# A change to a kernel

A Trainium2 kernel in raw Bass. Each change is traced through the code before it is run; then its result is given, and at the end why.

## The inputs

From the reference program:

~~~python
D_MODEL = 1024
BATCH = 1
SEQ = 256
DEPTH = 2
N_GROUPS = 4
GROUP_HEADS = 4
GROUP_WIDTH = D_MODEL // N_GROUPS
HEAD_DIM = GROUP_WIDTH // GROUP_HEADS
MIX_WIDTH = N_GROUPS * GROUP_WIDTH
CONV_WIDTH = 3
RWKV_DECAY_RANK = 64
RWKV_ICLR_RANK = 64
RWKV_GATE_RANK = 128
RWKV_GN_EPS = 64e-5
RET_CHUNK = 128
MLA_Q_RANK = 384
MLA_KV_RANK = 128
MLA_NOPE = 64
MLA_ROPE = 32
MLA_V = 64
ATTN_BLOCK = 128
D_FF = 2816
ROPE_BASE = 10000.0
NORM_EPS = 1e-6
MAX_POS_OFFSET = 4096
IN_SPLITS = (
    GROUP_WIDTH, GROUP_WIDTH, GROUP_WIDTH,
    GROUP_WIDTH, GROUP_WIDTH, GROUP_WIDTH,
    RWKV_DECAY_RANK, RWKV_DECAY_RANK,
    RWKV_ICLR_RANK, RWKV_ICLR_RANK,
    RWKV_GATE_RANK,
    GROUP_WIDTH, GROUP_WIDTH, GROUP_WIDTH, GROUP_WIDTH,
    MLA_Q_RANK, MLA_KV_RANK + MLA_ROPE,
)
IN_WIDTH = sum(IN_SPLITS)
N_MIXERS = 2
N_POOL_LAYERS = (DEPTH + 1) // 2
N_DN_LAYERS = DEPTH // 2
RMS_EPS = 1e-6
POOL_WINDOWS = (2, 4, 8, 16)
POOL_GROUPS = len(POOL_WINDOWS)
DN_CONV = 4
def setup_inputs(seed=0):
    out = dict(first_inputs(seed))
    for name, value in second_inputs(seed + 1).items():
        if name != "x":
            out[name + "_2"] = value
    return out
def setup_inputs(seed=0):
    import zlib
    import numpy as np
    out = dict(_drawn_inputs(seed))
    spreads = {}
    factors = {'rwkv_w2_f': 22.199,
     'rwkv_w2_b': 8.0,
     'rwkv_a2_b': 2.682,
     'rwkv_k_k': 87.629,
     'rwkv_lnx_b': 5.166,
     'ret_gn_g': 3.316,
     'mla_q_a_norm': 8.0,
     'mla_kv_a_norm': 4.969,
     'moe_router_b_2': 5.485,
     'rwkv_k_a': 2.718,
     'rwkv_lnx_g': 2.687}
    for name, (base, spread) in spreads.items():
        noise = np.random.default_rng([zlib.crc32(name.encode()), seed]).standard_normal(out[name].shape)
        drawn = base * np.exp(spread * noise) if base else spread * noise
        out[name] = __import__('jax').numpy.asarray(drawn.astype(out[name].dtype))
    for name, factor in factors.items():
        out[name] = (out[name] * factor).astype(out[name].dtype)
    return out
~~~

## The kernel

This version passes the check below. Parts that the changes do not touch are left out, as marked.

~~~python
from contextlib import ExitStack
import numpy as np
import concourse.bass as bass
from concourse import mybir
F32 = mybir.dt.float32
F32R = mybir.dt.float32r
BF16 = mybir.dt.bfloat16
I32 = mybir.dt.int32
U32 = mybir.dt.uint32
ALU = mybir.AluOpType
ACT = mybir.ActivationFunctionType
AX = mybir.AxisListType
P = 128
D = 1024
C = D // P
S = 256
# ... lines 17 to 19 left out
EF = 3584
GW = 256
FG = FF // GW
EG = EF // GW
E = 8
IN_W = 3488
# ... lines 26 to 31 stand in the diff
              ("rwkv_w0_b", 2), ("rwkv_a0_f", 2), ("rwkv_a0_b", 2), ("rwkv_k_k", 2), ("rwkv_k_a", 2),
              ("rwkv_r_k", 2), ("rwkv_lnx_g", 2), ("rwkv_lnx_b", 2), ("ret_gn_g", 2),
# ... lines 34 to 116 left out
    for g, width in enumerate((2, 4, 8, 16)):
# ... lines 118 to 138 left out
WORK = 10368
# ... lines 140 to 142 left out
def build(nc, a, out):
    with ExitStack() as ctx:
        def sb(name, shape, dt=F32):
            return ctx.enter_context(nc.sbuf_tensor(name, shape, dt))
        def sem(name):
            return ctx.enter_context(nc.semaphore(name))
# ... lines 149 to 151 left out
        raw = sb("raw", [P, RAW, TILE])
        whi = sb("whi", [P, SPLIT, TILE], F32R)
        wlo = sb("wlo", [P, SPLIT, TILE], F32R)
        xboth = sb("xboth", [P, C, 2, S], F32R)
        xhi, xlo = xboth[:, :, 0, :], xboth[:, :, 1, :]
        hhi = sb("hhi", [P, 2, 2, S], F32R)
        hlo = sb("hlo", [P, 2, 2, S], F32R)
        work = sb("work", [P, WORK])
        U = sb("U", [P, 32, S])
        rope = sb("rope", [P, 4, S])
# ... lines 162 to 173 left out
        ps = ctx.enter_context(nc.psum_tensor("ps", [P, 8, HALF], F32))
# ... lines 175 to 179 left out
        sil = work[:, 0:2 * 512].rearrange("p (a b) -> p a b", a=2)
        hid = work[:, 1024:1536]
# ... lines 182 to 188 stand in the diff
        hid_made = sem("hid_made")
        gate_summed = sem("gate_summed")
        gate_copied = sem("gate_copied")
        up_copied = sem("up_copied")
        hid_turned = sem("hid_turned")
        hid_hi = sem("hid_hi")
        go = {k: sem(f"go_{k}") for k in ("pe", "dve", "act")}
        items_ready = sem("items_ready")
        pool_in = sem("pool_in")
        x_loaded = [sem(f"x_loaded{t}") for t in range(TT)]
        consts_rest = sem("consts_rest")
        f = {k: sem(k) for k in FLAGS + SOLVE_FLAGS}
        staged = [sem(f"stage{i}") for i in range(max(len(LAYER_FLAGS), len(SECOND_FLAGS)))]
# ... lines 202 to 208 left out
        def take(eng, s, n=1):
            eng.wait_ge(s, n)
            eng.sem_clear(s)
# ... lines 212 to 214 left out
        def section_end_pool(pool):
            pool.wait_ge(f["arrived"], 3)
# ... lines 217 to 226 stand in the diff
            for i in range(2):
# ... lines 228 to 241 stand in the diff
            def step(g, m):
                load_tile(sp, m, cols(wg, row0, g * GW))
                load_tile(sp, m + 1, cols(wu, row0, g * GW))
                load_tile(sp, m + 2, cols(wd, frow0 + (g - 1) * GW, 0, D, 2))
            n += 2
            pairs = (groups - 1) // 2
# ... lines 248 to 252 left out
            load_tile(sp, n + 3 * (groups - 1), cols(wd, frow0 + (groups - 1) * GW, 0, D, 2))
# ... lines 254 to 266 stand in the diff
                    act.wait_ge(f["mean"], i - 1)
# ... lines 268 to 275 stand in the diff
                    act.sem_clear(f["transposed"])
                act.activation(xhi[:, c, :], turned_x(c, first), ACT.Copy, scale=gain(c)).then_inc(f["norm_hi"], 1)
        def mean_vector(dve, t):
            dve.wait_ge(f["sq_part"], 2 * t + 2)
            if t == TT - 1:
                dve.sem_clear(f["sq_part"])
            dve.tensor_scalar(tiny[:, 4 + t:5 + t], tiny[:, 2 * t:2 * t + 1], tiny[:, 2 * t + 1:2 * t + 2], EPS,
                              ALU.add, ALU.add).then_inc(f["mean"], 1)
        def rstd_vector(dve, t):
# ... lines 285 to 287 left out
            if t == TT - 1:
                dve.sem_clear(f["root"])
# ... lines 290 to 296 left out
        def norm_vector(dve, gain, first):
            scale_vector(dve)
            for c in range(C):
                dve.wait_ge(f["norm_hi"], c + 1)
                if c == C - 1:
                    dve.sem_clear(f["norm_hi"])
# ... lines 303 to 317 left out
        def enter_scalar(act, gain, order=PARTS, splits=None):
# ... lines 319 to 323 left out
            for s in range(2):
                act.wait_ge(f["transposed"], s + 1)
                if s == 1:
                    act.sem_clear(f["transposed"])
                for c in range(4 * s, 4 * s + 4):
                    act.activation(xhi[:, c, :], turned_x(c, FFN_BANK), ACT.Copy, scale=gain(c)).then_inc(f["norm_hi"], 1)
# ... lines 330 to 337 left out
        def enter_vector(dve, gain, splits=None):
            for c in range(C):
# ... lines 340 to 342 left out
                if c == C - 1:
                    dve.sem_clear(f["norm_hi"])
# ... lines 345 to 357 left out
        def enter_tensor(pe, order=PARTS):
# ... lines 359 to 364 left out
            first, second = [(0, c) for c in range(4)], [(1, c) for c in range(4)]
# ... lines 366 to 381 left out
        def row_tensor(pe):
            take(pe, f["scaled"])
            pe.sem_clear(f["x_part"])
# ... lines 385 to 394 left out
        def norm_tensor(pe, first):
            for t in range(TT):
                pe.wait_ge(f["scaled"], t + 1)
                if t == TT - 1:
                    pe.sem_clear(f["scaled"])
# ... lines 400 to 404 left out
        def wait_xt(pe, c):
            pe.wait_ge(f["xt_ready"], c + 1)
            if c == C - 1:
                pe.sem_clear(f["xt_ready"])
        FFN_BANK = 4
# ... lines 410 to 412 left out
        def refill_scalar(act, n):
# ... lines 414 to 420 stand in the diff
            take(pe, split_ready[n % SPLIT])
        def wide_fresh(pe, n, first_bank):
            take_split(pe, n)
# ... lines 424 to 449 left out
        def down(pe, n, hp, nt, last, banks=(0, 1, 2, 3), made="y_part", fresh=False, opened=lambda i: None):
# ... lines 451 to 466 left out
        def open_y(pe, banks):
            for b in range(banks):
                pe.matmul(ps[:, b, :], zero[:, 0:P], zero[:, :], start=True, stop=False,
                          skip_group_check=True)
        def ffn_steps(eng, n, groups, step):
            pairs = (groups - 1) // 2
# ... lines 473 to 496 left out
        def ffn_scalar(act, n, groups):
            def gate(m, q):
                take(act, tile_done[m % SPLIT])
                act.copy(two(sil[:, q, :]), two_parts(GATE_BANK)[1]).then_inc(gate_copied, 1)
# ... lines 501 to 503 left out
            def up(m):
                take(act, tile_done[m % SPLIT])
                act.copy(two(hid), two_parts(UP_BANK)[1]).then_inc(up_copied, 1)
# ... lines 507 to 517 left out
        def ffn_vector(dve, n, groups):
# ... lines 519 to 525 stand in the diff
                add_hi(sil[:, q, :], GATE_BANK)
                dve.drain()
                dve.tensor_tensor(two(sil[:, q, :]), two(sil[:, q, :]), bc(turn.rearrange("p t m -> p (t m)"), 2),
# ... lines 529 to 553 left out
        def add_y(dve, scale, after_first=lambda: None, mean_ahead=False):
            for i, (t, s) in enumerate(PARTS):
# ... lines 556 to 558 left out
                if i == len(PARTS) - 1:
                    dve.sem_clear(f["y_part"])
# ... lines 561 to 575 left out
        def start_tensor(pe):
            for i in range(SPLIT):
                pe.sem_inc(tile_done[i], 1)
            pe.wait_ge(f["consts"], 16)
        def start_vector(dve):
            for i in range(RAW):
                dve.sem_inc(raw_free[i], 1)
            dve.memset(zero[:, :], 0.0)
            for t in range(TT):
                dve.wait_ge(x_loaded[t], 16)
                for s in range(2):
                    dve.sem_inc(f["x_part"], 1)
# ... lines 588 to 611 left out
        def second_vec(name, first=0):
            at = DEPTH * NLV + SV[name] + first
            return lambda c: vec[:, at + c:at + c + 1]
# ... lines 615 to 654 left out
        def project_tile(pe, n, width, starts, token_major=(), fresh=False):
            take_split(pe, n)
            for b, (at, m) in enumerate(starts):
                bank = 2 * (n % SPLIT) + b
                for c in range(C):
                    if fresh and b == 0:
                        wait_xt(pe, c)
                    for k, (wp, part) in enumerate(PASSES):
                        xt = (xhi, xlo)[part]
                        wv = wp[:, n % SPLIT, c * width + at:c * width + at + m]
                        first, last = c == 0 and k == 0, c == C - 1 and k == 2
# ... lines 666 to 676 left out
        def project_scalar(act, n, total, dst, width=lambda j: TILE, ahead=lambda j: None):
            for j in range(-(-total // GW)):
# ... lines 679 to 681 left out
                act.copy(dst[:, 2 * j, :], ps[:, 2 * (m % SPLIT), 0:S])
                split_hi(act, m + SPLIT, width(j + SPLIT))
        def project_vector(dve, n, total, dst, rows=lambda j: slice(0, P), width=lambda j: TILE, ahead=lambda j: None):
# ... lines 685 to 694 stand in the diff
                    load_tile(sp, n + j, cols(w[name], row0(l) + 2 * j * P, 0, D, 2))
                return n + tiles
            def tensor(pe, n, l):
                for j in range(tiles):
                    down(pe, n + j, tuple([h[:, 2 * j + b, :] for b in range(2)] for h in (xhi, xlo)), TT,
                         j == tiles - 1, fresh=(j == 0))
                return n + tiles
            def scalar(act, n, l):
                early(act)
                for j in range(tiles - 1):
# ... lines 705 to 710 stand in the diff
                return n + tiles
            STREAM[part], TENSOR[part], VECTOR[part], SCALAR[part] = stream, tensor, vector, scalar
# ... lines 713 to 726 left out
        QD = 96
# ... lines 728 to 748 left out
        def mix_tile(pe, n, j, fresh):
            take_split(pe, n)
            width, bank_ = tile_width(j, IN_W), n % SPLIT
            for b, (at, m) in enumerate(in_starts(j)):
                for c in range(C):
                    if fresh and b == 0:
                        wait_xt(pe, c)
                    for k, (wp, part) in enumerate(PASSES):
                        xt = (xhi, xlo)[part]
                        first, last = c == 0 and k == 0, c == C - 1 and k == 2
# ... lines 759 to 935 left out
        def mla_norm_vector(dve):
# ... lines 937 to 939 left out
            for c in range(4):
                gain = layer_vec("mla_q_a_norm")(c) if c < 3 else layer_vec("mla_kv_a_norm")(0)
                st = dve.scalar_tensor_tensor(out=U[:, U_QA + c, :], in0=U[:, U_QA + c, :], scalar=gain,
# ... lines 943 to 1026 left out
            put_part(dve, 1, o)
            dve.drain().then_inc(f["ret_put"], 1)
# ... lines 1029 to 1035 stand in the diff
                    mla_norm_vector(dve)
                elif p == 6:
# ... lines 1038 to 1050 left out
                    ret_finish_vector(dve)
                elif p == 13:
# ... lines 1053 to 1059 stand in the diff
            o = halves_of(4, 1)
            dve.tensor_copy(xhi[:, 6:8, :], o)
            dve.drain()
            dve.tensor_tensor(xlo[:, 6:8, :], o, xhi[:, 6:8, :], ALU.subtract).then_inc(f["mla_put"], 1)
# ... lines 1064 to 1117 left out
        U_flat = U.rearrange("p b t -> p (b t)")
# ... lines 1119 to 1426 left out
        def rk_state_vector(dve, d, k):
            c = RANK[d][k]
            dve.wait_ge(f["rk_s"], 2 * (k - 1) + d + 1)
            for b in range(2):
                st = dve.scalar_tensor_tensor(out=rk_S[d][:, k - 1, b, :], in0=ps[:, H_BANK[d], (2 * (k - 1) + b) * 64:(2 * (k - 1) + b + 1) * 64],
# ... lines 1432 to 1447 left out
        def rk_vector(dve, n, l):
# ... lines 1449 to 1468 left out
            for b in range(2):
                st = dve.scalar_tensor_tensor(out=by_pair(rk_prod)[:, b, :], in0=U[:, U_R + b, :],
# ... lines 1471 to 1690 left out
        NH = 8
# ... lines 1692 to 1717 left out
        dn_out = work[:, 2048:4096].rearrange("p (h t) -> p h t", h=NH)
# ... lines 1719 to 1818 left out
        def dn_in_scalar(act, n, l):
# ... lines 1820 to 1832 left out
            for j in range(DN_TILES):
# ... lines 1834 to 1868 left out
                for b in range(2):
                    if j < DN_CONV:
                        tap = act.activation(dn_pre[j % 2][:, b, :], dn_bank(m, b), ACT.Copy,
                                             scale=second_vec("dn_conv_w_2")(72 + 2 * j + b))
# ... lines 1873 to 1879 left out
        def dn_in_vector(dve, n, l):
# ... lines 1881 to 1884 left out
            for j in range(DN_TILES):
# ... lines 1886 to 1938 left out
                if j < DN_CONV:
                    dve.wait_ge(f["dn_tap"], j + 1)
                    for k in (2, 1, 0):
                        for b in range(2):
                            st = 3 - k
                            dst = dn_pre[j % 2][:, b, st:S]
                            dve.scalar_tensor_tensor(out=dst, in0=dn_bank(m, b)[:, 0:S - st],
                                                     scalar=second_vec("dn_conv_w_2")(24 * k + 2 * j + b), in1=dst,
# ... lines 1947 to 1953 stand in the diff
            if round_:
# ... lines 1955 to 1959 left out
        def dn_core_tensor(pe):
# ... lines 1961 to 1979 left out
            def first(d):
# ... lines 1981 to 2002 left out
            def read_out(c, h, bank_):
                t, r = c // 2, HALVES[c % 2]
                dst = ps[:, bank_, h * 64:(h + 1) * 64]
# ... lines 2006 to 2035 left out
            for c in (1, 2):
# ... lines 2037 to 2040 left out
                for h in range(NH):
                    pe.matmul(quarter(first_bank, h), dn_kt[r, t, h, :], dn_U[r, t, h, :], start=False, stop=False,
                              skip_group_check=True)
# ... lines 2044 to 2078 left out
        def dn_core_scalar(act):
            def take_turned(round_, t, *pairs):
                act.wait_ge(f["dn_turned"], round_)
                for h in range(NH):
                    for dst, col in pairs:
                        st = act.activation(dst[:, t, h, :], ps[:, 6 + h // 4, (h % 4) * P:(h % 4 + 1) * P], ACT.Copy,
                                            scale=col[:, t, h:h + 1])
# ... lines 2086 to 2098 left out
            for c in (1, 2):
                act.wait_ge(f["dn_a"], c)
                act.copy(dn_A[:, c - 1], wide_two((6, 0)[c - 1])).then_inc(f["dn_as"], 1)
            for t in range(TT):
                act.wait_ge(f["dn_o"], t + 1)
                act.activation(dn_sq[:, t], wide_two((4, 2)[t]), ACT.Square).then_inc(f["dn_sqd"], 1)
            act.wait_ge(f["dn_om"], 2)
            act.activation(dn_ms, dn_tmp, ACT.Sqrt, bias=small("eps"), scale=1.0 / P).then_inc(f["dn_or"], 1)
            for t in range(TT):
                for q in range(2):
                    act.wait_ge(f["dn_om2"], 2 * t + q + 1)
                    act.copy(xhi[:, 4 * q:4 * q + 4, t * P:(t + 1) * P],
                             dn_out[:, 4 * q:4 * q + 4, t * P:(t + 1) * P]).then_inc(f["dn_hi"], 1)
        def dn_core_vector(dve):
# ... lines 2113 to 2169 left out
            for t in range(TT):
                tk = slice(t * P, (t + 1) * P)
                for q in range(2):
                    dve.wait_ge(f["dn_hi"], 2 * t + q + 1)
                    dve.tensor_tensor(xlo[:, 4 * q:4 * q + 4, tk], dn_out[:, 4 * q:4 * q + 4, tk],
                                      xhi[:, 4 * q:4 * q + 4, tk], ALU.subtract)
        TOP = 2
        OVER = 3
# ... lines 2178 to 2186 stand in the diff
            v = work[:, at:at + n]
            return v.rearrange("p (t e) -> p t e", t=TT) if dims else v
        m_at = [m0]
# ... lines 2190 to 2205 left out
        over = mt(8)
        pre = mt(8)
        hot_o = mt(8 * OVER).rearrange("p (k e) -> p k e", k=OVER)
# ... lines 2209 to 2214 stand in the diff
                wait_xt(pe, c)
            narrow_tensor(pe, 8)
# ... lines 2217 to 2224 left out
        def route_loads(act):
            act.dma_start(nar[:, 0:C * E].rearrange("p (c f) -> p c f", c=C),
                          flat2(a["moe_router_w_2"]).rearrange("(c p) f -> p c f", p=P)).then_inc(f["narrow_in"], 16)
            act.dma_start(bias_r, a["moe_router_b_2"].rearrange("o e -> (o e)").partition_broadcast(P)) \
# ... lines 2229 to 2235 stand in the diff
            act.activation(wts[:, :, 0:1], wts[:, :, 1:2], ACT.Exp).then_inc(f["top_exp"], 1)
            return n
        def make_pick(dve, dst, i):
# ... lines 2239 to 2317 left out
        EW = 512
        EN = EF // EW
        ITEM_TILES = 6 * EN
        hh, hl = (h.rearrange("p q b t -> p q (b t)").rearrange("p q (k t) -> p q k t", t=P) for h in (hhi, hlo))
        def xhalf(q):
            return slice(q * P, (q + 1) * P)
        def moe_stream(sp, n, l):
            wg, wu, wd = (a[k].rearrange("o e r c -> (o e r) c") for k in ("moe_w_gate_2", "moe_w_up_2",
# ... lines 2326 to 2376 stand in the diff
            def up(m, g, q):
                by_token(m, ps[:, 6, :], q)
# ... lines 2379 to 2382 left out
                tr.then_inc(hid_turned, 1)
# ... lines 2384 to 2397 stand in the diff
            def back(bank, t, s):
                return pe.matmul(ps[:, bank, :], gpick_t[:, t * P:(t + 1) * P], ye[:, s * HALF:(s + 1) * HALF],
# ... lines 2400 to 2411 left out
            def item(m, q, last=False):
                for g in range(1, EN):
                    G = q * EN + g
                    gate(m, G, q)
                    turn()
                    up(m + 2, G, q)
                    if g == 1:
                        take(pe, f["y_taken"])
                        open_y(pe, 2)
                    downs(m + 4, G - 1)
                    if g == 1:
                        back(3, 0, 0)
                        back(5, 0, 1)
                        back(7, 1, 0).then_inc(f["back"], 1)
                    elif g == 2:
                        take(pe, f["bank_read"])
                        back(3, 1, 1).then_inc(f["back"], 1)
                    elif g == 3:
                        turn_pick(5)
                    elif g == 4 and not last:
                        gather(7, 0).then_inc(f["gathered"], 1)
                    elif g == 5 and not last:
                        take(pe, f["bank_read"])
                        gather(3, 1).then_inc(f["gathered"], 1)
                    m += 6
                return m
            def between(m, q):
                G = (q + 1) * EN
                take(pe, f["xt_ready"])
                gate(m, G, 1 - q)
                turn()
                up(m + 2, G, 1 - q)
                downs(m + 4, G - 1, True)
# ... lines 2445 to 2452 left out
            pairs = pe.value_load(ids[0:1, 12:13], min_val=E // 2 - 1, max_val=SLOTS // 2 - 1)
# ... lines 2454 to 2463 left out
                    bk = back(4 + 2 * t + s, t, s)
# ... lines 2465 to 2479 stand in the diff
            def gather_hi(bank, b, q):
                return act.copy(xhi[:, 4 * b:4 * b + 4, xhalf(q)], four(bank))
            def y_copy():
                take(act, f["y_made"])
                act.copy(ye, ps[:, 0:2, :].rearrange("p a b -> p (a b)")).then_inc(f["y_taken"], 1)
            def item(m, q, end, last=False):
                for g in range(1, EN):
                    G = q * EN + g
                    gated(m, G, end)
                    if g == 4:
                        take(act, f["pick_turned"])
                        act.copy(gpick_t, ps[:, 5, 0:2 * P])
                    turned(G - 1)
                    if g == 5 and not last:
                        take(act, f["gathered"])
                        gather_hi(7, 0, 1 - q).then_inc(f["gather_hi"], 1)
                    elif g == 6 and not last:
                        take(act, f["gathered"])
                        gather_hi(3, 1, 1 - q).then_inc(f["gather_hi"], 1)
                    for k in range(2, 6):
                        next_split(m + k, end)
                    m += 6
                return m
            def between(m, q, end):
                G = (q + 1) * EN
                gated(m, G, end)
                turned(G - 1)
                for k in range(2, 6):
                    next_split(m + k, end)
                y_copy()
            take(act, f["gathered"])
# ... lines 2511 to 2525 stand in the diff
            turned(2 * EN - 1)
# ... lines 2527 to 2536 stand in the diff
                take(dve, hid_hi)
                dve.tensor_tensor(hl[:, g % 2], ps[:, 2, :].rearrange("p (k t) -> p k t", t=P), hh[:, g % 2],
# ... lines 2539 to 2549 left out
            def item(m, q, i, end, last=False):
                m += SPLIT
                for g in range(1, EN):
                    G = q * EN + g
                    refill(m, end)
                    if g == 2:
                        take(dve, f["back"])
                        add_back(3, 0, 0).then_inc(f["bank_read"], 1)
                    elif g == 3:
                        take(dve, f["back"])
                        add_back(3, 1, 1).then_inc(f["bank_read"], 1)
                    refill(m + 1, end)
                    turned(G - 1)
                    if g == 2:
                        add_back(5, 0, 1)
                    elif g == 5 and not last:
                        take(dve, f["gather_hi"])
                        gather_lo(7, 0, 1 - q)
                    elif g == 6 and not last:
                        take(dve, f["gather_hi"])
                        gather_lo(3, 1, 1 - q).then_inc(f["xt_ready"], 1)
                    refill(m + 2, end)
                    refill(m + 3, end)
                    make_hid(G)
                    if g == 1:
                        make_gpick(i)
                        if not last:
                            make_pick(dve, pick, i + 1)
                        dve.drain().then_inc(f["picked"], 1)
                    refill(m + 4, end)
                    if g == 2:
                        add_back(7, 1, 0)
                    refill(m + 5, end)
                    m += 6
                return m - SPLIT
            def between(m, q, end):
                G = (q + 1) * EN
                m += SPLIT
                refill(m, end)
                refill(m + 1, end)
                turned(G - 1)
                refill(m + 2, end)
                refill(m + 3, end)
                make_hid(G)
                refill(m + 4, end)
                refill(m + 5, end)
# ... lines 2596 to 2598 left out
            take(dve, f["gather_hi"])
# ... lines 2600 to 2614 stand in the diff
            turned(2 * EN - 1)
# ... lines 2616 to 2628 left out
        def add_ffn(part, gain, names, scale, in_layers, order=PARTS, mean_ahead=False):
# ... lines 2630 to 2652 left out
        add_ffn("ffn1", layer_vec("ffn1_norm"), ("ffn1_w_gate", "ffn1_w_up", "ffn1_w_down"), 0.5, True, mean_ahead=True)
        add_ffn("ffn2", layer_vec("ffn2_norm"), ("ffn2_w_gate", "ffn2_w_up", "ffn2_w_down"), 0.5, True)
# ... lines 2655 to 2665 stand in the diff
            def vector(dve, n, l):
                for t in range(TT):
                    rstd_vector(dve, t)
                take(dve, f["grow_in"], 16)
                for t in range(TT):
                    for s in range(2):
                        if then == "x_part" and (t, s) == PARTS[-1]:
                            mean_vector(dve, 0)
                        dve.scalar_tensor_tensor(out=x_half(t, s), in0=x_half(t, s), scalar=tiny[:, 6 + t:7 + t],
                                                 in1=grow[:, s * HALF:(s + 1) * HALF], op0=ALU.mult,
# ... lines 2676 to 2682 stand in the diff
        STREAM["out"], TENSOR["out"], VECTOR["out"] = out_stream, out_tensor, out_vector
        SCALAR["out"] = lambda act, n, l: n + 1
        def add_mix(part, tensor, vector, scalar, pool=None):
# ... lines 2686 to 2693 left out
        STREAM["pool"], TENSOR["pool"], VECTOR["pool"], SCALAR["pool"] = pool_stream, pool_tensor, pool_vector, pool_scalar
# ... lines 2695 to 2701 stand in the diff
        block = ctx.enter_context(nc.Block())
        @block.sync
        def _(sp):
# ... lines 2705 to 2712 left out
            for t in range(TT):
                sp.wait_ge(f["x_out"], 2 * t + 2)
# ... lines 2715 to 2730 left out
        def _(pe):
            run(pe, "pe", TENSOR, start_tensor)
        @block.vector
        def _(dve):
            run(dve, "dve", VECTOR, start_vector)
        @block.scalar
        def _(act):
            run(act, "act", SCALAR, start_scalar)
        @block.gpsimd
        def _(pool):
# ... lines 2741 to 2775 left out
~~~

## The check

Each version is built for the chip and then run in the instruction-level simulator with its race detector on. The run must end, and the outputs must be finite and agree with the reference within bounds. A version can fail by a data race, a semaphore race, a deadlock, NaN or inf, wrong values, a read of memory that it has not written, or a refusal by the build. The simulator fills memory that was never written with NaN and refuses most reads of bytes that still belong to an earlier tile.

## Change 1, to the kernel above

~~~diff
--- before.py
+++ after.py
@@ -26,6 +26,7 @@
 TILE = C * GW
 RAW = 6
 SPLIT = 3
+FAR = 6
 EPS = 1e-6
 HALF = 512
 LAYER_VECS = [("ffn1_norm", 8), ("mix_norm", 8), ("ffn2_norm", 8), ("conv_w", 6), ("rwkv_w0_f", 2),
@@ -182,7 +183,9 @@
         xs = work[:, 1536:1536 + TT * D].rearrange("p (t d) -> p t d", t=TT)
         raw_landed = [sem(f"raw_landed{i}") for i in range(RAW)]
         raw_free = [sem(f"raw_free{i}") for i in range(RAW)]
-        hi_ready = [sem(f"hi_ready{i}") for i in range(SPLIT)]
+        hi_ready = [sem(f"hi_ready{i}") for i in range(RAW)]
+        far_landed = [sem(f"far_landed{i}") for i in range(FAR)]
+        far_free = [sem(f"far_free{i}") for i in range(FAR)]
         split_ready = [sem(f"split_ready{i}") for i in range(SPLIT)]
         tile_done = [sem(f"tile_done{i}") for i in range(SPLIT)]
         hid_ready = [sem(f"hid_ready{i}") for i in range(2)]
@@ -217,10 +220,13 @@
             pool.sem_clear(flag_range)
             for k in go.values():
                 pool.sem_inc(k, 1)
-        def load_tile(sp, n, src):
-            take(sp, raw_free[n % RAW])
-            sp.dma_start(raw[:, n % RAW, 0:src.shape[1] * src.shape[2]]
-                         .rearrange("p (c f) -> p c f", c=src.shape[1]), src).then_inc(raw_landed[n % RAW], 16)
+        def raw_slot(n):
+            return raw[:, n % RAW, :], raw_landed[n % RAW], raw_free[n % RAW]
+        def load_tile(sp, n, src, slot_of=raw_slot):
+            buf, landed, free_ = slot_of(n)
+            take(sp, free_)
+            sp.dma_start(buf[:, 0:src.shape[1] * src.shape[2]]
+                         .rearrange("p (c f) -> p c f", c=src.shape[1]), src).then_inc(landed, 16)
         def load_apart(sp, n, src):
             take(sp, raw_free[n % RAW])
             dst = raw[:, n % RAW, :].rearrange("p (c a f) -> p c a f", c=C, a=2)
@@ -228,14 +234,16 @@
                 sp.dma_start(dst[:, :, i, :], src[:, :, 3 * i * P:(3 * i + 1) * P]).then_inc(raw_landed[n % RAW], 16)
         def cols(w, row0, col0, width=GW, blocks=C):
             return w[bass.ds(row0, blocks * P), bass.ds(col0, width)].rearrange("(c p) f -> p c f", p=P)
-        def split_hi(act, n, width=TILE, landed=16):
-            act.wait_ge(raw_landed[n % RAW], landed)
-            act.sem_clear(raw_landed[n % RAW])
-            act.copy(whi[:, n % SPLIT, 0:width], raw[:, n % RAW, 0:width]).then_inc(hi_ready[n % SPLIT], 1)
-        def split_lo(dve, n, width=TILE):
-            dve.tensor_tensor(wlo[:, n % SPLIT, 0:width], raw[:, n % RAW, 0:width], whi[:, n % SPLIT, 0:width],
+        def split_hi(act, n, width=TILE, landed=16, slot_of=raw_slot):
+            buf, here, _ = slot_of(n)
+            act.wait_ge(here, landed)
+            act.sem_clear(here)
+            act.copy(whi[:, n % SPLIT, 0:width], buf[:, 0:width]).then_inc(hi_ready[n % RAW], 1)
+        def split_lo(dve, n, width=TILE, slot_of=raw_slot):
+            buf, _, free_ = slot_of(n)
+            dve.tensor_tensor(wlo[:, n % SPLIT, 0:width], buf[:, 0:width], whi[:, n % SPLIT, 0:width],
                               ALU.subtract).then_inc(split_ready[n % SPLIT], 1)
-            dve.drain().then_inc(raw_free[n % RAW], 1)
+            dve.drain().then_inc(free_, 1)
         def ffn_stream(sp, n, wg, wu, wd, row0, frow0, groups):
             load_tile(sp, n, cols(wg, row0, 0))
             load_tile(sp, n + 1, cols(wu, row0, 0))
@@ -254,13 +262,13 @@
         PARTS = [(t, s) for t in range(TT) for s in range(2)]
         def x_half(t, s):
             return x[:, t, s * HALF:(s + 1) * HALF]
-        def squares_scalar(act):
+        def squares_scalar(act, scratch=work[:, WORK - HALF:WORK]):
             act.activation(tiny[:, 72:73], small("one"), ACT.Sqrt)
             for i, (t, s) in enumerate(PARTS):
                 act.wait_ge(f["x_part"], i + 1)
                 if i == len(PARTS) - 1:
                     act.sem_clear(f["x_part"])
-                act.activation(work[:, WORK - HALF:WORK], x_half(t, s), ACT.Square, scale=1.0 / 32,
+                act.activation(scratch, x_half(t, s), ACT.Square, scale=1.0 / 32,
                                accum_out=tiny[:, i:i + 1])
                 act.drain().then_inc(f["sq_part"], 1)
                 if i >= 2:
@@ -268,8 +276,8 @@
                     if i == len(PARTS) - 1:
                         act.sem_clear(f["mean"])
                     act.activation(tiny[:, 2 + i + 6:2 + i + 7], tiny[:, 2 + i:2 + i + 1], ACT.Sqrt).then_inc(f["root"], 1)
-        def norm_scalar(act, gain, first):
-            squares_scalar(act)
+        def norm_scalar(act, gain, first, scratch=work[:, WORK - HALF:WORK]):
+            squares_scalar(act, scratch)
             for c in range(C):
                 act.wait_ge(f["transposed"], c + 1)
                 if c == C - 1:
@@ -414,7 +422,7 @@
             take(act, tile_done[(n - 1) % SPLIT])
             split_hi(act, n - 1 + SPLIT)
         def refill_vector(dve, n):
-            take(dve, hi_ready[(n - 1) % SPLIT])
+            take(dve, hi_ready[(n - 1 + SPLIT) % RAW])
             split_lo(dve, n - 1 + SPLIT)
         PASSES = ((whi, 0), (wlo, 0), (whi, 1))
         def take_split(pe, n):
@@ -519,7 +527,7 @@
             def add_hi(dst, first_bank):
                 return dve.tensor_tensor(two(dst), two_parts(first_bank)[0], two(dst), ALU.add)
             def refill(m):
-                take(dve, hi_ready[m % SPLIT])
+                take(dve, hi_ready[m % RAW])
                 split_lo(dve, m)
             def gate_sum(q):
                 take(dve, gate_copied)
@@ -685,10 +693,10 @@
             for j in range(-(-total // GW)):
                 ahead(j)
                 m = n + j
-                take(dve, hi_ready[m % SPLIT])
+                take(dve, hi_ready[(m + SPLIT) % RAW])
                 dve.tensor_copy(dst[rows(j), 2 * j + 1, :], ps[rows(j), 2 * (m % SPLIT) + 1, 0:S])
                 split_lo(dve, m + SPLIT, width(j + SPLIT))
-        def add_out(part, name, row0=lambda l: l * D, early=lambda act: None, mean_ahead=False):
+        def add_out(part, name, row0=lambda l: l * D, early=lambda act: None, mean_ahead=False, begin=lambda dve: None):
             tiles = C // 2
             def stream(sp, n, l):
                 for j in range(tiles):
@@ -705,6 +713,7 @@
                     refill_scalar(act, n + j + 1)
                 return n + tiles
             def vector(dve, n, l):
+                begin(dve)
                 for j in range(tiles - 1):
                     refill_vector(dve, n + j + 1)
                 add_y(dve, 1.0, mean_ahead=mean_ahead)
@@ -1029,7 +1038,7 @@
         def mix_in_vector(dve, n, l):
             dve.wait_ge(consts_rest, 16)
             norm_vector(dve, layer_vec("mix_norm"), n % SPLIT)
-            take(dve, hi_ready[(n - 1) % SPLIT])
+            take(dve, hi_ready[(n - 1 + SPLIT) % RAW])
             split_lo(dve, n - 1 + SPLIT, in_width(SPLIT - 1))
             for p, j in enumerate(IN_ORDER):
                 if p == 4:
@@ -1053,7 +1062,7 @@
                     rk_key_vector(dve)
                 m = n + p
                 rows = slice(0, P if j < IN_TILES - 1 else 96)
-                take(dve, hi_ready[m % SPLIT])
+                take(dve, hi_ready[(m + SPLIT) % RAW])
                 dve.tensor_copy(U[rows, 2 * j + 1, :], half_of(m % SPLIT, 1, rows)).then_inc(f["in_dve"], 1)
                 split_lo(dve, m + SPLIT, in_width(p + SPLIT))
             dve.wait_ge(f["mla_o"], 1)
@@ -1947,7 +1956,7 @@
                                                      op0=ALU.mult, op1=ALU.add)
                         tap = d_()
                     tap.then_inc(f["dn_conv"], 1)
-                take(dve, hi_ready[m % SPLIT])
+                take(dve, hi_ready[(m + SPLIT) % RAW])
                 split_lo(dve, m + SPLIT)
             return n + DN_TILES
         def dn_turn_tensor(pe, round_, src, t):
@@ -2178,9 +2187,10 @@
         ITEMS = E + OVER
         SLOTS = ITEMS + ITEMS % 2
         moe_x = xs
-        moe_row = work[:, 3584:4608]
-        ye = work[:, 4608:5632]
-        m0 = 5632
+        moe_row = rope.rearrange("p a b -> p (a b)")
+        ye = moe_row
+        moe_scratch = sil[:, 0, :]
+        m0 = 3584
         def mt(n, *dims):
             at = m_at[0]
             m_at[0] += n
@@ -2209,6 +2219,22 @@
         mtmp = mt(8)
         bias_r = mt(8)
         ids_f = mt(16)
+        final_row = mt(D)
+        FAR_AT = WORK - 2 * TILE
+        assert m_at[0] <= FAR_AT
+        far = ([U_flat[:, i * TILE:(i + 1) * TILE] for i in range(4)]
+               + [work[:, FAR_AT + i * TILE:FAR_AT + (i + 1) * TILE] for i in range(2)])
+        RING = RAW + FAR
+        def moe_slots(n):
+            def slot_of(m):
+                s = (m - n) % RING
+                if s < RAW:
+                    return raw_slot(n + s)
+                return far[s - RAW], far_landed[s - RAW], far_free[s - RAW]
+            return slot_of
+        def open_far(dve):
+            for i in range(FAR):
+                dve.sem_inc(far_free[i], 1)
         def route_tensor(pe, n, l):
             norm_tensor(pe, FFN_BANK)
             for c in range(C):
@@ -2229,7 +2255,8 @@
                .then_inc(f["vecs"], 16)
             act.dma_start(moe_row, a["norm_ffn_g_2"][1, :].partition_broadcast(P)).then_inc(f["vecs"], 16)
         def route_scalar(act, n, l):
-            norm_scalar(act, second_vec("norm_ffn_g_2", C), FFN_BANK)
+            norm_scalar(act, second_vec("norm_ffn_g_2", C), FFN_BANK, moe_scratch)
+            act.dma_start(final_row, a["final_norm_g_2"].partition_broadcast(P)).then_inc(f["grow_in"], 16)
             dn_norm_small_scalar(act, None, E)
             refill_scalar(act, n)
             act.wait_ge(f["top"], 1)
@@ -2326,51 +2353,64 @@
                                                                           "moe_w_down_2"))
             def expert(i):
                 return sp.value_load(ids[0:1, bass.ds(i, 1)], min_val=0, max_val=E - 1)
-            def in_half(m, w, e, g):
-                for k in range(2):
-                    load_tile(sp, m + k, cols(w, e * D + k * HALF, g * EW, EW, C // 2))
-            def down_(m, e, g):
-                for k in range(2):
-                    load_tile(sp, m + k, cols(wd, e * EF + g * EW + k * GW, 0, D, 2))
-            def item(m, e, first_gate=True):
-                for g in range(1, EN):
-                    if g > 1 or first_gate:
-                        in_half(m, wg, e, g)
-                    in_half(m + 2, wu, e, g)
-                    down_(m + 4, e, g - 1)
-                    m += 6
-                return m
-            def between(m, e, nxt):
-                in_half(m, wg, nxt, 0)
-                in_half(m + 2, wu, nxt, 0)
-                down_(m + 4, e, EN - 1)
-            in_half(n, wg, 0, 0)
-            in_half(n + 2, wu, 0, 0)
+            slot_of = moe_slots(n)
+            def in_half(m, w, e, g, k):
+                load_tile(sp, m, cols(w, e * D + k * HALF, g * EW, EW, C // 2), slot_of)
+            def down_half(m, e, g, k):
+                load_tile(sp, m, cols(wd, e * EF + g * EW + k * GW, 0, D, 2), slot_of)
+            def tiles(m, e, nxt, first, last):
+                for i in range(first, last):
+                    g, k = i // 6 + 1, i % 2
+                    if i % 6 >= 4:
+                        down_half(m + i, e, g - 1, k)
+                    else:
+                        in_half(m + i, wg if i % 6 < 2 else wu, *((e, g) if g < EN else (nxt, 0)), k)
+            for k in range(2):
+                in_half(n + k, wg, 0, 0, k)
+            for k in range(2):
+                in_half(n + 2 + k, wu, 0, 0, k)
             n += 4
+            AHEAD = RING - 4
+            tiles(n, 0, 0, 0, AHEAD)
             take(sp, items_ready)
             pairs = sp.value_load(ids[0:1, 12:13], min_val=E // 2 - 1, max_val=SLOTS // 2 - 1)
             with long_loop(sp, pairs) as j:
-                for q in range(2):
-                    e = expert(j * 2 + q)
-                    m = item(n + q * ITEM_TILES, e)
-                    between(m, e, expert(j * 2 + (q + 1)))
-            e = expert(pairs * 2)
-            m = item(n, e)
-            nxt = expert(pairs * 2 + 1)
-            between(m, e, nxt)
-            m = item(n + ITEM_TILES, nxt)
-            down_(m, nxt, EN - 1)
+                e0 = expert(j * 2)
+                e1 = expert(j * 2 + 1)
+                tiles(n, e0, e1, AHEAD, ITEM_TILES)
+                e2 = expert(j * 2 + 2)
+                tiles(n + ITEM_TILES, e1, e2, 0, ITEM_TILES)
+                tiles(n + 2 * ITEM_TILES, e2, e2, 0, AHEAD)
+            e0 = expert(pairs * 2)
+            e1 = expert(pairs * 2 + 1)
+            tiles(n, e0, e1, AHEAD, ITEM_TILES)
+            tiles(n + ITEM_TILES, e1, e1, 0, ITEM_TILES - 6)
+            for k in range(2):
+                down_half(n + 2 * ITEM_TILES - 6 + k, e1, EN - 1, k)
             return n
         def moe_tensor(pe, n, l):
-            def by_token(m, dst, q):
+            first_tiles = range(n, n + SPLIT)
+            def upper(m):
+                if m not in first_tiles:
+                    pe.wait_ge(hi_ready[m % RAW], 1)
+                else:
+                    take_split(pe, m)
+            def lower(m):
+                if m not in first_tiles:
+                    take_split(pe, m)
+                    pe.sem_clear(hi_ready[m % RAW])
+            def by_token(m, dst, q, part_ready=lambda k: None):
                 for k in range(2):
-                    take_split(pe, m + k)
+                    part_ready(k)
+                    upper(m + k)
                     for c in range(C // 2):
-                        for s, (w, part) in enumerate(PASSES):
-                            mm = pe.matmul(dst, (xhi, xlo)[part][:, k * C // 2 + c, xhalf(q)],
-                                           w[:, (m + k) % SPLIT, c * EW:(c + 1) * EW],
-                                           start=(k == 0 and c == 0 and s == 0),
-                                           stop=(k == 1 and c == C // 2 - 1 and s == 2))
+                        for part in (xhi, xlo):
+                            pe.matmul(dst, part[:, k * C // 2 + c, xhalf(q)], whi[:, (m + k) % SPLIT, c * EW:(c + 1) * EW],
+                                      start=(k == 0 and c == 0 and part is xhi), stop=False)
+                    lower(m + k)
+                    for c in range(C // 2):
+                        mm = pe.matmul(dst, xhi[:, k * C // 2 + c, xhalf(q)], wlo[:, (m + k) % SPLIT, c * EW:(c + 1) * EW],
+                                       start=False, stop=(k == 1 and c == C // 2 - 1))
                     mm.then_inc(tile_done[(m + k) % SPLIT], 1)
             def gate(m, g, q):
                 by_token(m, ps[:, 4, :], q)
@@ -2384,14 +2424,19 @@
             def downs(m, g, final=False):
                 take(pe, hid_ready[0])
                 for k in range(2):
-                    take_split(pe, m + k)
-                    for b in range(2):
-                        for s in range(2):
-                            for p, (w, part) in enumerate(PASSES):
-                                mm = pe.matmul(ps[:, s, :], (hh, hl)[part][:, g % 2, 2 * k + b, :],
-                                               w[:, (m + k) % SPLIT, b * D + s * HALF:b * D + (s + 1) * HALF],
-                                               start=False, stop=(final and k == 1 and b == 1 and p == 2),
-                                               skip_group_check=True)
+                    def cols_of(b, s):
+                        return slice(b * D + s * HALF, b * D + (s + 1) * HALF)
+                    upper(m + k)
+                    for s in range(2):
+                        for b in range(2):
+                            for part in (hh, hl):
+                                pe.matmul(ps[:, s, :], part[:, g % 2, 2 * k + b, :], whi[:, (m + k) % SPLIT, cols_of(b, s)],
+                                          start=False, stop=False, skip_group_check=True)
+                    lower(m + k)
+                    for s in range(2):
+                        for b in range(2):
+                            mm = pe.matmul(ps[:, s, :], hh[:, g % 2, 2 * k + b, :], wlo[:, (m + k) % SPLIT, cols_of(b, s)],
+                                           start=False, stop=(final and k == 1 and b == 1), skip_group_check=True)
                     mm.then_inc(tile_done[(m + k) % SPLIT], 1)
                 if final:
                     pe.drain().then_inc(f["y_made"], 1)
@@ -2465,15 +2510,16 @@
             bk.then_inc(f["back"], 1)
             return n
         def moe_scalar(act, n, l):
+            slot_of = moe_slots(n)
             def next_split(m, end):
                 take(act, tile_done[m % SPLIT])
                 if m + SPLIT < end:
-                    split_hi(act, m + SPLIT)
+                    split_hi(act, m + SPLIT, slot_of=slot_of)
             def gated(m, g, end):
                 next_split(m, end)
                 take(act, tile_done[(m + 1) % SPLIT])
                 act.activation(sil[:, g % 2, :], ps[:, 4, :], ACT.Silu)
-                split_hi(act, m + 1 + SPLIT)
+                split_hi(act, m + 1 + SPLIT, slot_of=slot_of)
             def turned(g):
                 take(act, hid_turned)
                 act.copy(hh[:, g % 2], ps[:, 2, :].rearrange("p (k t) -> p k t", t=P)).then_inc(hid_hi, 1)
@@ -2511,15 +2557,15 @@
             for b in range(2):
                 hi = gather_hi(2 + b, b, 0)
             hi.then_inc(f["gather_hi"], 1)
-            far = n + 10 * ITEM_TILES
-            gated(n, 0, far)
-            next_split(n + 2, far)
-            next_split(n + 3, far)
+            open_end = n + 10 * ITEM_TILES
+            gated(n, 0, open_end)
+            next_split(n + 2, open_end)
+            next_split(n + 3, open_end)
             n += 4
             pairs = act.value_load(ids[0:1, 12:13], min_val=E // 2 - 1, max_val=SLOTS // 2 - 1)
             with long_loop(act, pairs):
                 for q in range(2):
-                    between(item(n + q * ITEM_TILES, q, far), q, far)
+                    between(item(n + q * ITEM_TILES, q, open_end), q, open_end)
             end = n + 2 * ITEM_TILES - 4
             between(item(n, 0, end), 0, end)
             item(n + ITEM_TILES, 1, end, True)
@@ -2527,10 +2573,11 @@
             y_copy()
             return n
         def moe_vector(dve, n, l):
+            slot_of = moe_slots(n)
             def refill(m, end):
                 if m < end:
-                    take(dve, hi_ready[m % SPLIT])
-                    split_lo(dve, m)
+                    dve.wait_ge(hi_ready[m % RAW], 1)
+                    split_lo(dve, m, slot_of=slot_of)
             def make_hid(g):
                 dve.tensor_tensor(hid, ps[:, 6, :], sil[:, g % 2, :], ALU.mult).then_inc(hid_made, 1)
             def turned(g):
@@ -2600,15 +2647,15 @@
             for b in range(2):
                 lo = gather_lo(2 + b, b, 0)
             lo.then_inc(f["xt_ready"], 1)
-            far = n + 10 * ITEM_TILES
+            open_end = n + 10 * ITEM_TILES
             for k in range(4):
-                refill(n + SPLIT + k, far)
+                refill(n + SPLIT + k, open_end)
             make_hid(0)
             n += 4
             pairs = dve.value_load(ids[0:1, 12:13], min_val=E // 2 - 1, max_val=SLOTS // 2 - 1)
             with long_loop(dve, pairs) as j:
                 for q in range(2):
-                    between(item(n + q * ITEM_TILES, q, j * 2 + q, far), q, far)
+                    between(item(n + q * ITEM_TILES, q, j * 2 + q, open_end), q, open_end)
             end = n + 2 * ITEM_TILES - 4
             between(item(n, 0, pairs * 2, end), 0, end)
             item(n + ITEM_TILES, 1, pairs * 2 + 1, end, True)
@@ -2655,11 +2702,10 @@
         add_ffn("ffn3", second_vec("norm_ffn_g_2"), ("ffn_w_gate_2", "ffn_w_up_2", "ffn_w_down_2"), 1.0, False, BY_HALF, True)
         same = lambda eng, n, l: n
         POOL["ffn1"] = lambda pool, n, l: rope_tables_pool(pool)
-        def add_final(part, gain, then):
-            grow = work[:, 8192:8192 + D]
+        def add_final(part, then):
+            grow = final_row
             def scalar(act, n, l):
-                act.dma_start(grow, a[gain].partition_broadcast(P)).then_inc(f["grow_in"], 16)
-                squares_scalar(act)
+                squares_scalar(act, moe_scratch)
                 return n
             def tensor(pe, n, l):
                 return n
@@ -2676,7 +2722,7 @@
                                                  op1=ALU.mult).then_inc(f[then], 1)
                 return n
             STREAM[part], TENSOR[part], VECTOR[part], SCALAR[part] = same, tensor, vector, scalar
-        add_final("final2", "final_norm_g_2", "x_out")
+        add_final("final2", "x_out")
         STREAM["mix_in"], TENSOR["mix_in"], VECTOR["mix_in"], SCALAR["mix_in"] = (mix_in_stream, mix_in_tensor, mix_in_vector,
                                                                                   mix_in_scalar)
         STREAM["rwkv"], TENSOR["rwkv"], VECTOR["rwkv"], SCALAR["rwkv"] = rk_out_stream, rk_tensor, rk_vector, rk_scalar
@@ -2695,7 +2741,7 @@
         STREAM["dn_in"], TENSOR["dn_in"], VECTOR["dn_in"], SCALAR["dn_in"] = (dn_in_stream, dn_in_tensor, dn_in_vector,
                                                                               dn_in_scalar)
         add_mix("dn_core", dn_core_tensor, dn_core_vector, dn_core_scalar)
-        add_out("dn_out", "dn_w_out_2", lambda l: 0, route_loads, True)
+        add_out("dn_out", "dn_w_out_2", lambda l: 0, route_loads, True, open_far)
         STREAM["route"] = lambda sp, n, l: n
         TENSOR["route"], VECTOR["route"], SCALAR["route"] = route_tensor, route_vector, route_scalar
         STREAM["moe"], TENSOR["moe"], VECTOR["moe"], SCALAR["moe"] = moe_stream, moe_tensor, moe_vector, moe_scalar
~~~

### Trace

1. The hunks in order.
- `FAR = 6`; `hi_ready` grows from 3 to 6 semaphores; `far_landed` and `far_free` add 12.
- `load_tile`, `split_hi`, `split_lo` take `slot_of`; `split_hi` signals `hi_ready[n % RAW]`.
- `squares_scalar`, `norm_scalar` take `scratch`.
- Six vector waits outside the MoE get the new `hi_ready` index; `add_out` gains `begin`.
- `moe_row` and `ye` move onto `rope`; `m0` becomes 3584; `final_row`; `far` is four slots in `U_flat` and two in `work`; `RING` = 12; `open_far`.
- `route_scalar` uses `moe_scratch` and loads `final_row` on `grow_in`.
- `moe_stream` is rewritten and issues 8 more tiles before `items_ready`.
- `moe_tensor` gets `upper`/`lower`; PE clears `hi_ready`.
- `moe_scalar`, `moe_vector` use `slot_of`; the vector `refill` waits without clearing.
- `add_final` reads `final_row`; `dn_out` gets `open_far`.

2. `hi_ready` outside the MoE. The producer of tile t increments `hi_ready[t % 6]`. `refill_vector` splits `n - 1 + SPLIT` and takes `(n - 1 + SPLIT) % RAW`. The project, mix and dn loops split `m + SPLIT` and take `(m + SPLIT) % RAW`. The ffn `refill(m)` splits m and takes `m % RAW`. All name the split tile. An ffn loop trip is 2 groups × 3 = 6 tiles, so the index repeats per trip. The splits in `start_*` and `enter_*` are left out.

3. Space. TILE = 8 × 256 = 2048. `U_flat` is 32 × 256 = 8192 = 4 × 2048. FAR_AT = 10368 − 4096 = 6272, and the second slot ends at 10368. The assert: the old region began at 5632 and stayed below the scratch at 9856 at most; now 3584 + used + 1024 ≤ 6272 needs used ≤ 1664. The `mt` calls are mostly left out, so the sum cannot be formed. `rope` is 4 × 256 = 1024 = D, the shape of `moe_row`. No SBUF tensor is added. Fifteen semaphores are added; the old count is not printed.

4. Ring indices. EN = 3584/512 = 7, ITEM_TILES = 42, a trip is 84 tiles = 7 × 12 = 14 × 6 = 28 × 3. All three engines build `moe_slots(n)` from the entry n0, before `n += 4`. Tiles n0..n0+5 take s = 0..5, `raw_slot(n0 + s)`, the same raw slots that the earlier section's splits of n0..n0+2 use by default. Tiles n0+6..n0+11 take `far[0..5]`; n0+12 returns to raw slot `n0 % 6`. The `free_` token released by `split_lo` is the one `load_tile` takes 12 tiles later.

5. Stream order, with n = n0+4. `tiles`: i = 0,1 gate g=1; 2,3 up g=1; 4,5 down g=0. i = 36..39 have g = 7, so `(nxt, 0)`; i = 40,41 are down 6 of e. This is the old `item` plus `between`. The prefetch covers i = 0..7 with expert 0. A trip issues 34 + 42 + 8 = 84 tiles; the tail 34 + 36 + 2, ending at n + 80 = `n + 2 * ITEM_TILES - 4`. The largest index read is `pairs * 2 + 1`, as before. Is item 0 expert 0? The old stream loaded `in_half(n, wg, 0, 0)` with constant 0 and then `expert(0)` for the same item, so correct results already required it.

6. Can the prefetch block? Twelve tiles for twelve slots: raw tokens come from earlier `split_lo` calls, far tokens from `open_far`; none needs `items_ready`. `far_free` are separate `sem` calls. The contents of `flag_range` are left out; its name points at `f` and `staged`, and `raw_free` is allocated the same way.

7. Overwriting `U` and `work[6272:10368]` early. SP waits on `far_free`, incremented by `dve.sem_inc` at the start of the `dn_out` vector part. The Trainium skill, page "PSUM — Partial Sum Buffer", warns that a sequencer increment does not mean earlier engine instructions completed. `dn_core_vector` ends on a subtract, which reads `work[2048:4096]` and `xhi`, outside the far slots. SP is also ordered otherwise: before far slot 0 it takes `raw_free` for n0+5, held by tile n0−1, released by `dve.drain().then_inc(free_, 1)` in that tile's `split_lo`. With four out tiles, `refill_vector(n_out + 1)` splits n_out+3 = n0−1, inside `dn_out`. That drain follows all `dn_core` vector work, and its `hi_ready` follows an ACT copy in `dn_out` that itself took PE's `tile_done`. So far writes come after all three engines left `dn_core`. Two later users of the region, the scratch `work[9856:]` and `grow` at 8192, are both moved by the diff. `nar` and `route_vector` are left out.

8. `moe_scratch` is `sil[:, 0, :]`, `work[0:512]`. In route, ACT writes it and drains before `sq_part`; the first Silu comes later on ACT. In `final2`, the last DVE reader `make_hid` precedes the `x_part` increments ACT waits on. Each Square is followed by `act.drain()`.

9. `final_row`. The DMA is issued in route into a fresh `mt(D)` range; ACT has by then passed `transposed`, after `dn_out`. The reader does `take(dve, f["grow_in"], 16)` in `final2`. Does a `sem_clear(flag_range)` fall between them? `narrow_in` and `vecs` are already incremented in `dn_out` by `route_loads` and consumed in route, and `x_part` crosses parts too, so parts exist without that clear; where `section_end_pool` runs is left out.

10. `ye` aliases `moe_row`. The first `y_copy` follows `y_made`, after a whole item of matmuls that needed `xt_ready` of the gathered rows. The reader of `moe_row` is left out; it belongs to the preparation of those rows. In item 0, `back` at g = 1 reads `ye` before any `y_copy`, against `gpick_t` whose first contents are unchanged.

11. `hi_ready` in the MoE. For tile m ≥ n0+3: ACT increments, PE and DVE both `wait_ge(…, 1)`, DVE's subtract increments `split_ready`, PE `take_split` and then clears. The clear follows DVE's wait through `split_ready`. The next increment, tile m+6, follows `take(act, tile_done[(m+3) % 3])`, raised by a PE matmul after the clear. DVE's wait for m+6: could it see m's stale 1? DVE waited on `hi_ready` of m+3, which ACT raised after `tile_done` of m, raised after the clear. Closed. Tiles n0..n0+2 were taken and cleared by the route section's DVE, and `first_tiles` uses `take_split` only. Loop and tail tiles are numbered from n0+4, never in `first_tiles`.

12. Matmul reorder. `whi` reads follow `upper`, `wlo` reads follow `lower`; `tile_done` sits on the last matmul, and the Trainium skill, page "TensorE: Matmul & The Clock Gate", states matmuls complete in program order. The three products hi·hi, lo·hi, hi·lo remain; `start` is on the first only. `downs` keeps `start=False` after `open_y`, with one `stop` per bank. DVE reads `whi` while PE reads it: two reads.

13. Weighing. No printed line yields a certain fault. Possible ones rest on omitted lines: the assert or semaphore count, a flag clear over `grow_in`, a leftover user of `U`. The riskiest new access is the far-slot DMA, closed by `take(sp, free_)` behind `dve.drain().then_inc(free_, 1)`; next the shared `hi_ready`, closed by `take_split(pe, m)` before the clear. A pass is expected.

Verdict before the run: it passes the check (chance of passing: 66 in 100).

### Result

The version passed the check. It also gave the right result on a Trainium2 chip.

## Why change 1 passed

A near version failed with a semaphore race:

~~~text
SemaphoreRace: PE (I-9700) clears semaphore 113:hi_ready1 from 1 to 0 and is not ordered after DVE (I-14853)'s wait for it >= 1, which this update can make false again: on hardware the wait may pass before that, after it, or never.
~~~

From that version to this one:

~~~diff
--- before.py
+++ after.py
@@ -2393,5 +2393,5 @@
             def upper(m):
                 if m not in first_tiles:
-                    take(pe, hi_ready[m % RAW])
+                    pe.wait_ge(hi_ready[m % RAW], 1)
                 else:
                     take_split(pe, m)
@@ -2399,4 +2399,5 @@
                 if m not in first_tiles:
                     take_split(pe, m)
+                    pe.sem_clear(hi_ready[m % RAW])
             def by_token(m, dst, q, part_ready=lambda k: None):
                 for k in range(2):
~~~

The most fragile place is `hi_ready` in the MoE. The change gives it two waiters and one clearer. ACT's `split_hi` increments `hi_ready[n % RAW]`. DVE's `refill` does `dve.wait_ge(hi_ready[m % RAW], 1)` without clearing, and PE waits in `upper`.

The deciding rule comes from the message: a clear must be ordered after every wait that it can make false again. `lower` supplies that order, since `take_split(pe, m)` stands before `pe.sem_clear(hi_ready[m % RAW])`. `take_split` takes `split_ready[m % SPLIT]`, which only the subtract in `split_lo` raises for that tile, and DVE issues that subtract after its own wait.

In the near version `upper` used `take(pe, hi_ready[m % RAW])`, which is `wait_ge` followed at once by `sem_clear`. PE then depended on ACT's increment alone. This matches the message: PE (I-9700) clears `hi_ready1` from 1 to 0, unordered with DVE (I-14853)'s wait for >= 1, likely the wait in the MoE `refill`. On a chip, a clear that lands first would leave DVE without the count. PE would then stall on `split_ready`, and tile m+6 would never be split, so a hang is likely (not run).

The `take` calls on `hi_ready` outside the MoE are safe from this race because DVE is the only waiter printed there.

The trace in hindsight. The forecast was right. Step 11 decided it: "The clear follows DVE's wait through `split_ready`" is the order that the near version lacked. One sentence of step 11 is false: tiles n0..n0+2 were not all taken by the route section's DVE. With n0 = n_out+4, the three `refill_vector(dve, n + j + 1)` calls of `dn_out` split n0−1, n0 and n0+1, so only n0+2 falls to route, where `refill_scalar(act, n)` is printed and the vector side is left out. The conclusion for `first_tiles` does not change.

Step 6 guessed at `flag_range` from its name. Steps 2, 3, 7, 9 and 10 rested on left-out lines: the first splits, the `mt` sum, `nar` and `route_vector`, the place of `section_end_pool`, the reader of `moe_row`. Step 10's statement on what `gpick_t` holds in item 0 is also not shown: the line that raises the first `y_taken` is left out. The result settles some of these for this input: the assert `m_at[0] <= FAR_AT` and the 15 added semaphores build, `grow_in` survives until `final2`, and no race was reported on the far slots or on `ye`. Step 13 ranked the far-slot DMA above `hi_ready`; the near run failed on `hi_ready`.

To carry over. When a change gives a cleared semaphore a second waiting engine, replace wait-and-clear by a plain wait, unless the clear already stands behind a signal that the other waiter raises after its own wait. Check that the one clear stands behind a signal that the other waiter raises only after its own wait.
